# A change to a kernel

A Trainium2 kernel in Tile for eight cores. Each change is traced through the code before it is run; then its result is given, and at the end why.

## The reference

~~~python
import jax, jax.numpy as jnp
from jax import lax
import numpy as np
D_MODEL = 1024
BATCH = 1
SEQ = 1024
DEPTH = 1
CHUNK = 64
MIX_WIDTH = D_MODEL
CONV_WIDTH = MIX_WIDTH // 2
RET_WIDTH = MIX_WIDTH - CONV_WIDTH
RET_HEADS = 4
RET_HEAD_DIM = RET_WIDTH // RET_HEADS
CONV_KERNEL = 31
D_FF = 4 * D_MODEL
ROPE_BASE = 10000.0
EPS = 1e-6
IN_WIDTH = 2 * CONV_WIDTH + 4 * RET_WIDTH
kernel_name = "hybrid_conv_retention_encoder"
def rms_norm(x, g):
    xf = x.astype(jnp.float32)
    y = xf * lax.rsqrt(jnp.mean(xf * xf, axis=-1, keepdims=True) + EPS)
    return (y * g.astype(jnp.float32)).astype(x.dtype)
def layer_norm(x, g, b):
    xf = x.astype(jnp.float32)
    mu = jnp.mean(xf, axis=-1, keepdims=True)
    var = jnp.mean(jnp.square(xf - mu), axis=-1, keepdims=True)
    y = (xf - mu) * lax.rsqrt(var + EPS)
    return (y * g.astype(jnp.float32) + b.astype(jnp.float32)).astype(x.dtype)
def conv_group(u, w_dw, b_dw, ln_g, ln_b):
    a, gate = jnp.split(u, 2, axis=-1)
    h = a * jax.nn.sigmoid(gate)
    h = lax.conv_general_dilated(
        h, w_dw[:, None, :], window_strides=(1,),
        padding=[(CONV_KERNEL - 1, 0)],
        dimension_numbers=("NWC", "WIO", "NWC"),
        feature_group_count=CONV_WIDTH) + b_dw
    h = layer_norm(h, ln_g, ln_b)
    return jax.nn.silu(h)
def rotary(x, cos, sin):
    x1, x2 = jnp.split(x, 2, axis=-1)
    c = cos[None, :, None, :]
    s = sin[None, :, None, :]
    return jnp.concatenate([x1 * c - x2 * s, x1 * s + x2 * c], axis=-1)
def chunk_retention(q, k, v):
    b, s, h, d = q.shape
    n = s // CHUNK
    dt = q.dtype
    q = q.reshape(b, n, CHUNK, h, d)
    k = k.reshape(b, n, CHUNK, h, d)
    v = v.reshape(b, n, CHUNK, h, d)
    log_gamma = jnp.log(1.0 - jnp.exp2(-5.0 - jnp.arange(h, dtype=jnp.float32)))
    idx = jnp.arange(CHUNK, dtype=jnp.float32)
    dist = jnp.abs(idx[:, None] - idx[None, :])
    d_intra = jnp.exp(log_gamma[:, None, None] * dist[None]).astype(dt)
    w_key = jnp.exp(log_gamma[:, None] * (CHUNK - 1 - idx)[None]).astype(dt)
    w_qry = jnp.exp(log_gamma[:, None] * (idx + 1.0)[None]).astype(dt)
    g_chunk = jnp.exp(log_gamma * CHUNK).astype(dt)[None, :, None, None]
    scores = jnp.einsum("bnihd,bnjhd->bnhij", q, k) * d_intra
    o_intra = jnp.einsum("bnhij,bnjhe->bnihe", scores, v)
    kv = jnp.einsum("bnjhd,hj,bnjhe->nbhde", k, w_key, v)
    def step(state, kv_c):
        return state * g_chunk + kv_c, state
    _, s_prev = lax.scan(step, jnp.zeros((b, h, d, d), dt), kv)
    o_inter = jnp.einsum("bnihd,hi,nbhde->bnihe", q, w_qry, s_prev)
    return (o_intra + o_inter).reshape(b, s, h, d)
def retention_group(q, k, v, g, norm_g, cos, sin):
    b, s, _ = q.shape
    q = rotary(q.reshape(b, s, RET_HEADS, RET_HEAD_DIM), cos, sin)
    k = rotary(k.reshape(b, s, RET_HEADS, RET_HEAD_DIM), cos, sin) * (RET_HEAD_DIM ** -0.5)
    v = v.reshape(b, s, RET_HEADS, RET_HEAD_DIM)
    o = chunk_retention(q, k, v)
    o = rms_norm(o, norm_g.reshape(RET_HEADS, RET_HEAD_DIM))
    return o.reshape(b, s, RET_WIDTH) * jax.nn.silu(g)
def setup_float32(seed: int = 0) -> dict:
    key = jax.random.key(0)
    ks = jax.random.split(key, 16)
    f32 = jnp.float32
    nrm = lambda k, shape, scale: jax.random.normal(k, shape, f32) * scale
    return {
        "x": nrm(ks[0], (BATCH, SEQ, D_MODEL), 1.0),
        "norm1_g": 1.0 + nrm(ks[1], (DEPTH, D_MODEL), 0.02),
        "w_in": nrm(ks[2], (DEPTH, D_MODEL, IN_WIDTH), D_MODEL ** -0.5),
        "conv_w": nrm(ks[3], (DEPTH, CONV_KERNEL, CONV_WIDTH), CONV_KERNEL ** -0.5),
        "conv_b": nrm(ks[4], (DEPTH, CONV_WIDTH), 0.02),
        "conv_ln_g": 1.0 + nrm(ks[5], (DEPTH, CONV_WIDTH), 0.02),
        "conv_ln_b": nrm(ks[6], (DEPTH, CONV_WIDTH), 0.02),
        "ret_norm_g": 1.0 + nrm(ks[7], (DEPTH, RET_WIDTH), 0.02),
        "w_out": nrm(ks[8], (DEPTH, MIX_WIDTH, D_MODEL), MIX_WIDTH ** -0.5),
        "norm2_g": 1.0 + nrm(ks[9], (DEPTH, D_MODEL), 0.02),
        "w_ff1": nrm(ks[10], (DEPTH, D_MODEL, D_FF), D_MODEL ** -0.5),
        "w_ff2": nrm(ks[11], (DEPTH, D_FF, D_MODEL), D_FF ** -0.5),
        "final_g": 1.0 + nrm(ks[12], (D_MODEL,), 0.02),
    }
def reference_float32(x, norm1_g, w_in, conv_w, conv_b, conv_ln_g, conv_ln_b, ret_norm_g,
              w_out, norm2_g, w_ff1, w_ff2, final_g):
    s = x.shape[1]
    pos = jnp.arange(s, dtype=jnp.float32)
    inv_freq = ROPE_BASE ** (-jnp.arange(0, RET_HEAD_DIM, 2, dtype=jnp.float32) / RET_HEAD_DIM)
    ang = pos[:, None] * inv_freq[None, :]
    cos = jnp.cos(ang).astype(x.dtype)
    sin = jnp.sin(ang).astype(x.dtype)
    split_at = [2 * CONV_WIDTH + i * RET_WIDTH for i in range(4)]
    for l in range(DEPTH):
        h = rms_norm(x, norm1_g[l])
        u = h @ w_in[l]
        u_conv, q, k, v, g = jnp.split(u, split_at, axis=-1)
        a_out = conv_group(u_conv, conv_w[l], conv_b[l], conv_ln_g[l], conv_ln_b[l])
        b_out = retention_group(q, k, v, g, ret_norm_g[l], cos, sin)
        x = x + jnp.concatenate([a_out, b_out], axis=-1) @ w_out[l]
        h = rms_norm(x, norm2_g[l])
        x = x + jnp.square(jax.nn.relu(h @ w_ff1[l])) @ w_ff2[l]
    return rms_norm(x, final_g)
_first_inputs = setup_float32
def setup_float32(seed=0):
    import zlib
    import numpy as np
    out = dict(_first_inputs(seed))
    spreads = {}
    factors = {'norm1_g': 2.859,
     'conv_b': 15.958,
     'conv_ln_g': 46.488,
     'conv_ln_b': 52.475,
     'ret_norm_g': 20.415,
     'norm2_g': 10.484,
     'final_g': 8.263}
    for name, (base, spread) in spreads.items():
        noise = np.random.default_rng([zlib.crc32(name.encode()), seed]).standard_normal(out[name].shape)
        drawn = base * np.exp(spread * noise) if base else spread * noise
        out[name] = __import__('jax').numpy.asarray(drawn.astype(out[name].dtype))
    for name, factor in factors.items():
        out[name] = (out[name] * factor).astype(out[name].dtype)
    return out
_narrow_inputs = setup_float32
def setup_float32(seed=0):
    out = dict(_narrow_inputs(seed))
    wider = {'conv_ln_g': 4.18, 'conv_ln_b': 3.82, 'ret_norm_g': 3.73, 'final_g': 3.23}
    for name, times in wider.items():
        mean = out[name].mean()
        out[name] = (mean + times * (out[name] - mean)).astype(out[name].dtype)
    return out
_drawn_inputs = setup_float32
def setup_float32(seed=0):
    import zlib
    import numpy as np
    out = dict(_drawn_inputs(seed))
    spreads = {}
    factors = {}
    for name, (base, spread) in spreads.items():
        noise = np.random.default_rng([zlib.crc32(name.encode()), seed]).standard_normal(out[name].shape)
        drawn = base * np.exp(spread * noise) if base else spread * noise
        out[name] = __import__('jax').numpy.asarray(drawn.astype(out[name].dtype))
    for name, factor in factors.items():
        out[name] = (out[name] * factor).astype(out[name].dtype)
    return out
def setup_inputs():
    return {k: jnp.asarray(v).astype(jnp.bfloat16) for k, v in setup_float32(0).items()}
def reference(**inputs):
    out = reference_float32(**{k: v.astype(jnp.float32) for k, v in inputs.items()})
    return jax.tree.map(lambda v: v.astype(jnp.bfloat16), out)
~~~

## The kernel

This version passes the check below.

~~~python
import numpy as np
import ml_dtypes
import concourse.bass as bass
from concourse import mybir
from concourse.libnrt import (
    get_dma_mask_from_physical,
    logical_to_physical_core_id,
    PhysicalAddress,
)
BF = mybir.dt.bfloat16
F32 = mybir.dt.float32
ALU = mybir.AluOpType
ACTF = mybir.ActivationFunctionType
ENG = mybir.EngineType
EPS = 1e-6
S, D, H, HD = 1024, 1024, 4, 128
NT = 31
P = 128
FF_LOC = 2048
PH = ((0, 64, 2, 0), (64, 32, 4, 512), (96, 32, 4, 768))
def input_shard_spec():
    return {
        "w_ff1": (None, None, "hbm"),
        "w_ff2": (None, "hbm", None),
    }
TA = 128 + 64 + 16 + 24 + 62
TB = 512 + 512 + 256
def _block(r):
    return r ^ 1
def _tables():
    pos = np.arange(S, dtype=np.float64)
    inv = 10000.0 ** (-np.arange(0, HD, 2, dtype=np.float64) / HD)
    ang = pos[:, None] * inv[None, :]
    lg = np.log(1.0 - np.exp2(-5.0 - np.arange(H, dtype=np.float64)))
    gq = np.exp(lg[None, :] * (pos[:, None] - 512.0))
    gk = np.exp(-lg[None, :] * (pos[:, None] - 512.0)) * HD ** -0.5
    j = np.arange(P)[:, None]
    i = np.arange(P)[None, :]
    ta = np.zeros((8, P, TA))
    tb = np.zeros((8, P, TB))
    for r in range(8):
        par = r % 2
        blk = _block(r)
        blocks = (blk, blk ^ 1)
        heads = (2 * par, 2 * par + 1)
        cs, sn = [], []
        for gt in (gk, gq):
            for b in blocks:
                rows = slice(b * P, (b + 1) * P)
                for h in heads:
                    cs.append(np.cos(ang[rows]) * gt[rows, h : h + 1])
                    sn.append(np.sin(ang[rows]) * gt[rows, h : h + 1])
        dm = []
        for h in heads:
            same = (j // 64) == (i // 64)
            dm.append(np.where(i >= j, 1.0, np.where(same, np.exp(2.0 * lg[h] * (j - i)), 0.0)))
        tb[r] = np.concatenate(cs + sn + dm, axis=1)
        mask = np.zeros((P, 16))
        for q in range(4):
            mask[:, q] = float(q < r // 2)
        mask[0:32, 8] = float(blocks[0] > 0)
        mask[32:64, 8] = float(blocks[1] > 0)
        mask[:, 9] = blk % 2
        mask[:, 10] = 1 - blk % 2
        own = [2 * par, 2 * par + 1, 2 - 2 * par, 3 - 2 * par]
        order = list(range(8)) + [8 + g * 4 + o for g in range(3) for o in own]
        perm = np.zeros((P, 24))
        for c, o in enumerate(order):
            perm[o, c] = 1.0
        sel = np.zeros((P, 62))
        for a in range(2):
            for t in range(NT):
                sel[t * 4 + 2 * par + a, a * NT + t] = 0.5
        ta[r] = np.concatenate([np.eye(P), np.tile(np.eye(64), (2, 1)), mask, perm, sel], axis=1)
    f = ml_dtypes.bfloat16
    return ta.reshape(8 * P, TA).astype(f), tb.reshape(8 * P, TB).astype(f)
def _peer(arm, rank):
    base = arm.logical - arm.logical % 8
    phys = logical_to_physical_core_id(base + rank, arm.node_id_4, trn_type="TRN2")
    pa = PhysicalAddress.from_phys(phys % 128, node_id=arm.node_id_4)
    mask = get_dma_mask_from_physical(arm.pa.phys, pa.phys)
    return pa, mask
def kernel(tc, ins, outs):
    nc = tc.nc
    out = outs[0]
    V, A, G, T = nc.vector, nc.scalar, nc.gpsimd, nc.tensor
    MUL, ADD, SUB = ALU.mult, ALU.add, ALU.subtract
    groups = [list(range(8))]
    ta_np, tb_np = _tables()
    taba = nc.inline_tensor(ta_np, name="taba")
    tabb = nc.inline_tensor(tb_np, name="tabb")
    pid = nc.partition_id()
    par = pid % 2
    npar = (pid + 1) % 2
    row0 = (pid // 2) * 256 + npar * P
    prow0 = pid * P
    halo0 = (((pid // 2) * 2 + npar + 7) % 8) * P + 96
    phalo0 = ((pid + 7) % 8) * P + 96
    x = ins["x"]
    w_in = ins["w_in"][0]
    def gate(ins_, *after):
        for a in after:
            tc.add_manual_dep(
                ins_.ins,
                a.ins.name,
                mybir.DependencyInfo(mybir.DependencyClass.Sync, mybir.DependencyReason.DATA),
                reason="load after",
            )
    from contextlib import ExitStack
    with ExitStack() as es:
        es.enter_context(nc.allow_low_precision("bf16 matmul operands"))
        wp = es.enter_context(tc.tile_pool(name="wp", bufs=1))
        sp = es.enter_context(tc.tile_pool(name="sp", bufs=1))
        rp = es.enter_context(tc.tile_pool(name="rp", bufs=2))
        pm = es.enter_context(tc.tile_pool(name="pm", bufs=8, space=bass.MemoryType.PSUM))
        def bank(name):
            return pm.tile([P, 512], F32, name=name, tag="mm")
        def tbank(name):
            return pm.tile([P, 8, P], BF, name=name, tag="mm")
        def S_(shape, name, dt=BF, tag=None):
            return sp.tile(shape, dt, name=name, tag=tag or name)
        sall = S_([P, 8, 256], "sall")
        crecv = S_([P, 256], "crecv")
        rrecv = S_([P, 2, P], "rrecv")
        hpar = S_([P, 8, P], "hpar")
        fpar = S_([P, D], "fpar")
        gat = [[S_([P, 4, D // PH[j][2]], f"gat{b}{j}") for j in range(3 - (b == 0))] for b in range(2)]
        gat[0].append(nc.dram_tensor("gat02", (4, PH[2][1], D), BF, kind="Internal"))
        es.enter_context(
            tc.manual_schedule(engines={ENG.PE, ENG.Activation, ENG.DVE, ENG.SP, ENG.Pool})
        )
        ca = S_([P, TA], "ca")
        cb = S_([P, TB], "cb")
        xo = S_([P, 2, D], "xo")
        xh = S_([64, D], "xh")
        n1r = S_([8, P], "n1r")
        prow = S_([20, P], "prow")
        cbr = S_([1, 256], "cbr")
        cwr = S_([124, P], "cwr")
        wkv = wp.tile([P, 8, 2, 256], BF, name="wkv", tag="wkv")
        wq = wp.tile([P, 8, 256], BF, name="wq")
        wg = wp.tile([P, 8, 256], BF, name="wg")
        wag = wp.tile([P, 8, 2, 256], BF, name="wag", tag="wag")
        wo = wp.tile([P, 8, D], BF, name="wo")
        w1 = wp.tile([P, 8, FF_LOC], BF, name="w1")
        w2 = wp.tile([P, 16, D], BF, name="w2")
        ld = nc.sync.dma_start
        ld(out=xo[:, 1], in_=x[0, bass.ds(prow0, P), :])
        nc.scalar.dma_start(out=ca[:], in_=taba[bass.ds(pid * P, P), :])
        nc.scalar.dma_start(out=n1r[:], in_=ins["norm1_g"].rearrange("o (a c) -> (o a) c", c=P))
        ld(out=xo[:, 0], in_=x[0, bass.ds(row0, P), :])
        wkv_src = w_in[:, 1536:2560].rearrange("(k p) (t c) -> p k t c", p=P, c=512)
        for k0, k1 in ((0, 2), (2, 4), (4, 8)):
            for t in range(2):
                ld(out=wkv[:, k0:k1, t], in_=wkv_src[:, k0:k1, t, bass.ds(par * 256, 256)])
        ld(out=xh[0:32], in_=x[0, bass.ds(halo0, 32), :])
        ld(out=xh[32:64], in_=x[0, bass.ds(phalo0, 32), :])
        ld(out=wq[:], in_=w_in[:, 1024:1536].rearrange("(k p) c -> p k c", p=P)[:, :, bass.ds(par * 256, 256)])
        ld(out=cwr[:], in_=ins["conv_w"].rearrange("o t (a c) -> (o t a) c", c=P))
        ld(out=cb[:], in_=tabb[bass.ds(pid * P, P), :])
        wag_src = w_in[:, 0:1024].rearrange("(k p) (t c) -> p k t c", p=P, c=512)
        for t in (1, 0):
            ld(out=wag[:, :, t], in_=wag_src[:, :, t, bass.ds(par * 256, 256)])
        ld(out=wg[:], in_=w_in[:, 2560:3072].rearrange("(k p) c -> p k c", p=P)[:, :, bass.ds(par * 256, 256)])
        for k, (nm, n) in enumerate([("norm2_g", 8), ("conv_ln_g", 4), ("conv_ln_b", 4), ("ret_norm_g", 4)]):
            o = [0, 8, 12, 16][k]
            ld(out=prow[o : o + n, :], in_=ins[nm].rearrange("o (a c) -> (o a) c", c=P))
        ld(out=cbr[:], in_=ins["conv_b"][:, bass.ds(par * 256, 256)])
        cosT = cb[:, 0:512].rearrange("p (h c) -> p h c", c=64)
        sinT = cb[:, 512:1024].rearrange("p (h c) -> p h c", c=64)
        dm = cb[:, 1024:1280].rearrange("p (h c) -> p h c", c=P)
        ident = ca[:, 0:128]
        r64 = ca[:, 128:192]
        msk = ca[:, 192:208]
        perm = ca[0:20, 208:228]
        selw = ca[0:124, 232:294]
        zer = S_([P, 512], "zer")
        V.memset(zer[:], 0.0)
        warm = S_([P, 1], "warm", F32)
        V.memset(warm[:], 0.0)
        A.activation(warm[:], warm[:], ACTF.Silu)
        onesb = S_([P, P], "onesb")
        V.memset(onesb[:], 1.0)
        ones1 = S_([1, P], "ones1")
        V.memset(ones1[:], 1.0)
        mh = S_([P, 4], "mh", F32)
        V.memset(mh[:], -0.5)
        def rsq(dst, src, n=1):
            G.tensor_scalar(dst, src, EPS, None, ADD)
            G.tensor_tensor(dst, dst, mh[0 : dst.shape[0], 0:n], ALU.pow)
        def sumsq(junk, src, scale, acc):
            V.scalar_tensor_tensor(junk, src, scale, src, MUL, MUL, accum_out=acc)
        with tc.collective(
            replica_groups=groups,
            shared_outs=[t[:] for t in (sall, crecv, rrecv, hpar, fpar, *gat[0], *gat[1])],
            sems=14,
        ) as cc:
            s_state, s_c, s_r, s_h, *s_more = cc.sems
            s_f, s_g = s_more[0:4], s_more[4:10]
            def to_peer(*sends):
                for arm in tc.SwitchCoreId(engines=[ENG.Pool], n=128):
                    pa, mask = _peer(arm, (arm.logical % 8) ^ 1)
                    for dst, src, sem in sends:
                        cc.remote_dma(dst, src, remote_sem=sem, pid=pa.pnc, routing_id=pa.rid, dma_engine_mask=mask)
                    for dst, src, sem in sends:
                        cc.wait_inc(sem, mask.bit_count(), acquire=[dst])
            pwm = bank("pwm")
            for _ in range(6):
                T.matmul(pwm[:], zer[:, 0:P], zer[:], start=True, stop=True)
            xg = S_([P, 8, 320], "xg")
            xg4 = xg[:].rearrange("p k (b c) -> p k b c", b=2)
            ss1 = S_([P, 2], "ss1", F32)
            r1 = S_([P, 2], "r1", F32)
            junk = S_([P, D], "junk")
            g1 = S_([P, 8], "g1", F32)
            tp1 = bank("tp1")
            tx = [[tbank("tx"), tbank("tx")] for _ in range(2)]
            for b in (1, 0):
                for k in range(8):
                    T.transpose(tx[b][k // 4][:, k % 4, :], xo[:, b, k * P : (k + 1) * P], ident)
                if b == 1:
                    T.matmul(tp1[:, 0:8], n1r[:], ident[0:8, 0:8], start=True, stop=True)
                    V.tensor_copy(g1[:], tp1[:, 0:8])
                    A.activation(junk[:], xo[:, 1], ACTF.Square, scale=1.0 / 32, accum_out=ss1[:, 1:2])
                for q in range(2):
                    ks = slice(4 * q, 4 * q + 4)
                    if b and q:
                        for k in range(4, 8):
                            A.activation(xg4[:, k, b, 32:160], tx[b][1][:, k % 4, :], ACTF.Copy, scale=g1[:, k : k + 1])
                    else:
                        V.tensor_tensor(
                            xg4[:, ks, b, 32:160], tx[b][q][:, 0:4, :], g1[:, ks].unsqueeze(2).to_broadcast([P, 4, P]), MUL
                        )
            A.activation(junk[:], xo[:, 0], ACTF.Square, scale=1.0 / 32, accum_out=ss1[:, 0:1])
            rsq(r1[:], ss1[:], 2)
            mskf = S_([P, 16], "mskf", F32)
            V.tensor_copy(mskf[:], msk)
            ssh = S_([64, 1], "ssh", F32)
            A.activation(junk[0:64, :], xh[:], ACTF.Square, scale=1.0 / 32, accum_out=ssh[:])
            rh = S_([64, 1], "rh", F32)
            rsq(rh[:], ssh[:])
            G.tensor_tensor(rh[:], rh[:], mskf[0:64, 8:9], MUL)
            wT = S_([P, 2, NT], "wT")
            w64 = S_([P, 2, NT, 64], "w64")
            def w64_build(ct):
                G.tensor_tensor(
                    w64[:, ct],
                    r64.unsqueeze(1).to_broadcast([P, NT, 64]),
                    wT[:, ct].unsqueeze(2).to_broadcast([P, NT, 64]),
                    MUL,
                )
            kq = S_([P, 8, P], "kq")
            rot = S_([P, 8, P], "rot")
            tA = S_([P, 8, P], "tA")
            tB = S_([P, 8, P], "tB")
            vb = S_([P, 4, P], "vb")
            def rotary(sl):
                q4 = kq[:, sl].rearrange("p h (t c) -> p h t c", t=2)
                a4 = tA[:, sl].rearrange("p h (t c) -> p h t c", t=2)
                b4 = tB[:, sl].rearrange("p h (t c) -> p h t c", t=2)
                o4 = rot[:, sl].rearrange("p h (t c) -> p h t c", t=2)
                c3, s3 = cosT[:, sl], sinT[:, sl]
                V.tensor_tensor(a4, q4, c3.unsqueeze(2).to_broadcast([P, 4, 2, 64]), MUL)
                V.tensor_tensor(b4[:, :, 0, :], q4[:, :, 1, :], s3, MUL)
                V.tensor_tensor(b4[:, :, 1, :], q4[:, :, 0, :], s3, MUL)
                V.tensor_tensor(o4[:, :, 0, :], a4[:, :, 0, :], b4[:, :, 0, :], SUB)
                V.tensor_tensor(o4[:, :, 1, :], a4[:, :, 1, :], b4[:, :, 1, :], ADD)
            def flat(ap):
                return ap.rearrange("p a c -> p (a c)")
            pkv = [bank("pkv"), bank("pkv")]
            for k0 in (0, 4):
                for b in (1, 0):
                    for k in range(k0, k0 + 4):
                        T.matmul(
                            pkv[b][:],
                            xg[:, k, b * 160 + 32 : b * 160 + 160],
                            wkv[:, k].rearrange("p t c -> p (t c)"),
                            start=k == 0,
                            stop=k == 7,
                        )
            for b in (1, 0):
                A.activation(flat(kq[:, 2 * b : 2 * b + 2]), pkv[b][:, 0:256], ACTF.Copy, scale=r1[:, b : b + 1])
                V.tensor_scalar(flat(vb[:, 2 * b : 2 * b + 2]), pkv[b][:, 256:512], r1[:, b : b + 1], None, MUL)
            th = tbank("th")
            for k in range(8):
                T.transpose(th[:, k, 0:64], xh[:, k * P : (k + 1) * P], ident[0:64, 0:64])
            tp2 = bank("tp2")
            T.matmul(tp2[:, 0:62], cwr[:], selw, start=True, stop=True)
            V.tensor_copy(wT[:].rearrange("p a t -> p (a t)"), tp2[:, 0:62])
            w64_build(0)
            w64_build(1)
            rotary(slice(0, 4))
            V.tensor_tensor(
                xg4[:, :, :, 0:32],
                th[:, :, 0:64].rearrange("p k (b c) -> p k b c", b=2),
                g1[:].unsqueeze(2).unsqueeze(3).to_broadcast([P, 8, 2, 32]),
                MUL,
            )
            dg = S_([P, 2, 2, P], "dg")
            dgh = S_([64, 2, 64], "dgh")
            for b in range(2):
                V.tensor_scalar(dg[:, 0, b], ident, r1[:, b : b + 1], None, MUL)
                V.scalar_tensor_tensor(dg[:, 1, b], ident, r1[:, b : b + 1], dg[:, 0, b], MUL, SUB)
            V.tensor_scalar(dgh[:, 0], ident[0:64, 0:64], rh[:], None, MUL)
            V.scalar_tensor_tensor(dgh[:, 1], ident[0:64, 0:64], rh[:], dgh[:, 0], MUL, SUB)
            pq = [bank("pq0"), bank("pq1")]
            for b in range(2):
                for k in range(8):
                    T.matmul(
                        pq[b][:, 0:256], xg[:, k, b * 160 + 32 : b * 160 + 160], wq[:, k, :], start=k == 0, stop=k == 7
                    )
                A.activation(flat(kq[:, 4 + 2 * b : 6 + 2 * b]), pq[b][:, 0:256], ACTF.Copy, scale=r1[:, b : b + 1])
            pS = bank("pS")
            pT = bank("pT")
            for h in range(2):
                for b in range(2):
                    T.matmul(
                        pT[:, h * P : (h + 1) * P], rot[:, 2 * b + h, :], vb[:, 2 * b + h, :], start=b == 0, stop=b == 1
                    )
            for c in range(4):
                T.matmul(pS[:, c * P : (c + 1) * P], rot[:, c, :], vb[:, c, :], start=True, stop=True)
            st_mine = S_([P, 256], "st_mine")
            A.activation(st_mine[:], pT[:, 0:256], ACTF.Copy)
            inc_s = cc.remote_dma_broadcast_einops(
                sall[:], st_mine[:], remote_sem=s_state, repeat="R p f -> S p R f"
            )
            trig_s = cc.last_trigger
            cc.wait_inc(s_state, inc_s, acquire=[sall[:]])
            for a, base in ((2, 512), (3, 512), (0, 0), (1, 0)):
                off = (par if a % 2 == 0 else npar) * 256 + base
                d = ld(
                    out=wo[:, 2 * a : 2 * a + 2, :],
                    in_=ins["w_out"][0][bass.ds(off, 256), :].rearrange("(k p) c -> p k c", p=P),
                )
                gate(d, trig_s)
            w1s = ins["w_ff1"][0].rearrange("(k p) c -> p k c", p=P)
            w2s = ins["w_ff2"][0].rearrange("(k p) c -> p k c", p=P)
            for f in range(1):
                ld(out=w1[:, :, f * 512 : (f + 1) * 512], in_=w1s[:, :, f * 512 : (f + 1) * 512])
            mI = S_([P, 4, P], "mI")
            G.tensor_tensor(
                mI[:], ident.unsqueeze(1).to_broadcast([P, 4, P]), msk[:, 0:4].unsqueeze(2).to_broadcast([P, 4, P]), MUL
            )
            rotary(slice(4, 8))
            sS = S_([P, 512], "sS")
            A.activation(sS[:], pS[:], ACTF.Copy)
            hT = S_([P, 2, 320], "hT")
            rbc = S_([P, 320], "rbc", F32)
            def inproj(ct, half):
                ps = bank("pag")
                for k in range(8):
                    T.matmul(
                        ps[:, 0:320], wag[:, k, half, ct * P : (ct + 1) * P], xg[:, k, :], start=k == 0, stop=k == 7
                    )
                return ps
            qkT = S_([P, 8, P], "qkT")
            for ct in range(2):
                pgt = inproj(ct, 1)
                pa_ = inproj(ct, 0)
                if ct == 0:
                    pr = bank("pr")
                    pr3 = pr[:, 0:320].rearrange("p (b c) -> p b c", b=2)
                    for part in range(2):
                        T.matmul(pr3[:, :, 32:160], onesb[:], dg[:, part], start=part == 0, stop=part == 1)
                    for part in range(2):
                        T.matmul(
                            pr3[:, :, 0:32],
                            onesb[0:64, :],
                            dgh[:, part].rearrange("p (b c) -> p b c", b=2),
                            start=part == 0,
                            stop=part == 1,
                        )
                    A.activation(rbc[:], pr[:, 0:320], ACTF.Copy)
                    tqk = tbank("tqk")
                    for h in range(8):
                        T.transpose(tqk[:, h, :], rot[:, h, :], ident)
                gg = rp.tile([P, 320], BF, name="gg")
                aa = rp.tile([P, 320], BF, name="aa")
                tg = rp.tile([P, 320], BF, name="tg")
                V.tensor_tensor(gg[:], pgt[:, 0:320], rbc[:], MUL)
                A.activation(tg[:], gg[:], ACTF.Tanh, scale=0.5)
                V.tensor_tensor(aa[:], pa_[:, 0:320], rbc[:], MUL)
                V.scalar_tensor_tensor(hT[:, ct, :], tg[:], 1.0, aa[:], ADD, MUL)
                if ct == 0:
                    A.activation(flat(qkT[:]), flat(tqk[:]), ACTF.Copy)
            pst0 = bank("pst0")
            for q in range(4):
                T.matmul(
                    pst0[:, 0:256],
                    mI[:, q, :],
                    sall[:, bass.ds(par + 2 * q, 1), :].rearrange("p a c -> p (a c)"),
                    start=q == 0,
                    stop=q == 3,
                )
            psc = bank("psc")
            for c in range(4):
                T.matmul(psc[:, c * P : (c + 1) * P], qkT[:, c, :], qkT[:, 4 + c, :], start=True, stop=True)
            tpar = bank("tpar")
            T.matmul(tpar[:, 0:20], prow[:], perm, start=True, stop=True)
            st0 = S_([P, 2, 256], "st0")
            sm = S_([P, 4, P], "sm")
            V.tensor_tensor(
                sm[:].rearrange("p (b h) c -> p b (h c)", b=2),
                psc[:].rearrange("p (b h c) -> p b (h c)", b=2, c=P),
                flat(dm).unsqueeze(1).to_broadcast([P, 2, 256]),
                MUL,
            )
            for b in range(2):
                V.scalar_tensor_tensor(
                    st0[:, b], sS[:, 256 - b * 256 : 512 - b * 256], mskf[:, 9 + b : 10 + b], pst0[:, 0:256], MUL, ADD
                )
            parc = S_([P, 20], "parc", F32)
            V.tensor_copy(parc[:], tpar[:, 0:20])
            g2, lng, lnb, rg = (parc[:, a:b] for a, b in ((0, 8), (8, 12), (12, 16), (16, 20)))
            cpar = S_([P, 2, 2, 256], "cpar")
            csend = S_([P, 256], "csend")
            bst = S_([P, 3, 6], "bst", F32)
            mv = S_([P, 2], "mv", F32)
            def taps(ct):
                pcv = [bank("pcv"), bank("pcv")]
                h3 = hT[:, ct].rearrange("p (b c) -> p b c", b=2)
                for t in range(NT):
                    for i in range(2):
                        jj = t % 2
                        T.matmul(
                            pcv[i][64 * jj : 64 * jj + 64, 0:256],
                            w64[64 * i : 64 * i + 64, ct, t, :],
                            h3[64 * i : 64 * i + 64, :, 2 + t : 2 + t + P],
                            start=t < 2,
                            stop=t >= NT - 2,
                            skip_group_check=True,
                        )
                A.activation(cpar[:, ct, 0], pcv[0][:, 0:256], ACTF.Copy)
                V.tensor_copy(cpar[:, ct, 1], pcv[1][:, 0:256])
            def conv_rows(ct):
                pcs = bank("pcs")
                T.matmul(
                    pcs[:, 0:256].rearrange("p (b c) -> p b c", b=2),
                    ones1[:],
                    cbr[:, ct * P : (ct + 1) * P].unsqueeze(1).to_broadcast([1, 2, P]),
                    start=True,
                    stop=False,
                    skip_group_check=True,
                )
                for b in (1, 0):
                    for i in range(2):
                        o = b * P + i * 64
                        T.matmul(
                            pcs[:, o : o + 64],
                            cpar[:, ct, i, b * P : b * P + P],
                            r64,
                            start=False,
                            stop=True,
                            skip_group_check=True,
                        )
                A.activation(csend[:, ct * P : (ct + 1) * P], pcs[:, P : 2 * P], ACTF.Copy)
                return pcs
            taps(0)
            po = bank("po")
            for c in (2, 3, 0, 1):
                T.matmul(po[:, c * P : (c + 1) * P], sm[:, c, :], vb[:, c, :], start=True, stop=False)
                T.matmul(
                    po[:, c * P : (c + 1) * P],
                    qkT[:, 4 + c, :],
                    st0[:, c // 2, (c % 2) * P : (c % 2 + 1) * P],
                    start=False,
                    stop=True,
                )
            sso = S_([P, 4], "sso", F32)
            for c in range(4):
                pc_ = po[:, c * P : (c + 1) * P]
                A.activation(junk[:, 0:P], pc_, ACTF.Square, scale=HD ** -0.5, accum_out=sso[:, c : c + 1])
            ro = S_([P, 4], "ro", F32)
            rsq(ro[:], sso[:], 4)
            gs = S_([P, 4, P], "gs")
            yr = S_([P, 4, P], "yr")
            ty = [tbank("ty0"), tbank("ty1")]
            rsend = S_([P, 2, P], "rsend")
            rown = S_([P, 2, P], "rown")
            def grows(b, pg, k0, k1):
                for k in range(k0, k1):
                    T.matmul(
                        pg[:, 0:256], xg[:, k, b * 160 + 32 : b * 160 + 160], wg[:, k, :], start=k == 0, stop=k == 7
                    )
            def gated(b, pg):
                A.activation(flat(gs[:, 2 * b : 2 * b + 2]), pg[:, 0:256], ACTF.Silu, scale=r1[:, b : b + 1])
                for c in (2 * b, 2 * b + 1):
                    V.scalar_tensor_tensor(
                        yr[:, c, :], po[:, c * P : (c + 1) * P], ro[:, c : c + 1], gs[:, c, :], MUL, MUL
                    )
            def ret_turn(b):
                for h in range(2):
                    T.transpose(ty[b][:, h, :], yr[:, 2 * b + h, :], ident)
            def ret_cols(b, dst):
                if b == 1:
                    V.tensor_tensor(dst[:], ty[b][:, 0:2, :], rg[:, 0:2].unsqueeze(2).to_broadcast([P, 2, P]), MUL)
                else:
                    for h in range(2):
                        A.activation(dst[:, h, :], ty[b][:, h, :], ACTF.Copy, scale=rg[:, h : h + 1])
            pg1 = bank("pg1")
            grows(1, pg1, 0, 8)
            gated(1, pg1)
            taps(1)
            pcs0 = conv_rows(0)
            ret_turn(1)
            ret_cols(1, rsend)
            V.bn_stats(bst[:, 0], pcs0[:, 0:P])
            pcs1 = conv_rows(1)
            V.bn_stats(bst[:, 1], pcs1[:, 0:P])
            to_peer((rrecv[:], rsend[:], s_r), (crecv[:], csend[:], s_c))
            pg0 = [bank("pg0"), bank("pg0")]
            for h in range(2):
                for k in range(8):
                    T.matmul(
                        pg0[h][:, 0:P], xg[:, k, 32:160], wg[:, k, h * P : (h + 1) * P], start=k == 0, stop=k == 7
                    )
            bn_i = V.bn_stats(bst[:, 2], crecv[:])
            for f in range(1, 3):
                d = ld(out=w1[:, :, f * 512 : (f + 1) * 512], in_=w1s[:, :, f * 512 : (f + 1) * 512])
                gate(d, bn_i)
            V.bn_aggr(mv[:], bst[:].rearrange("p a c -> p (a c)"))
            lrs = S_([P, 1], "lrs", F32)
            V.tensor_scalar(lrs[:], mv[:, 1:2], EPS, None, ADD)
            G.tensor_tensor(lrs[:], lrs[:], mh[:, 0:1], ALU.pow)
            for h in range(2):
                A.activation(gs[:, h, :], pg0[h][:, 0:P], ACTF.Silu, scale=r1[:, 0:1])
            for c in range(2):
                V.scalar_tensor_tensor(yr[:, c, :], po[:, c * P : (c + 1) * P], ro[:, c : c + 1], gs[:, c, :], MUL, MUL)
            pw = [bank("pw0"), bank("pw1")]
            def wout(n, src, kk, start=False, stop=False):
                for a in range(len(kk)):
                    for c in range(4):
                        T.matmul(
                            pw[n][:, c * P : (c + 1) * P],
                            wo[:, kk[a], (4 * n + c) * P : (4 * n + c + 1) * P],
                            src[:, a, :],
                            start=start and a + c == 0,
                            stop=stop and a == len(kk) - 1,
                            skip_group_check=True,
                        )
            def residual(n, start=False):
                for c in range(4):
                    T.matmul(
                        pw[n][:, c * P : (c + 1) * P],
                        xo[:, 0, (4 * n + c) * P : (4 * n + c + 1) * P],
                        ident,
                        start=start and c == 0,
                        stop=False,
                        skip_group_check=True,
                    )
            residual(0, start=True)
            wout(0, rrecv, (6, 7))
            wout(1, rrecv, (6, 7), start=True)
            residual(1)
            ret_turn(0)
            ret_cols(0, rown)
            zc = S_([P, 4, P], "zc")
            V.tensor_scalar(zc[:, 0, :], pcs0[:, 0:P], mv[:, 0:1], lrs[:], SUB, MUL)
            V.tensor_scalar(zc[:, 1, :], pcs1[:, 0:P], mv[:, 0:1], lrs[:], SUB, MUL)
            V.tensor_scalar(flat(zc[:, 2:4]), crecv[:], mv[:, 0:1], lrs[:], SUB, MUL)
            tz = [tbank("tz0"), tbank("tz1")]
            yTc = S_([P, 4, P], "yTc")
            wout(0, rown, (4, 5))
            for ct in range(4):
                T.transpose(tz[ct // 2][:, ct % 2, :], zc[:, ct, :], ident)
            for ct in range(4):
                A.activation(
                    yTc[:, ct, :], tz[ct // 2][:, ct % 2, :], ACTF.Silu, scale=lng[:, ct : ct + 1], bias=lnb[:, ct : ct + 1]
                )
            wout(1, rown, (4, 5))
            for n, a in ((0, 0), (0, 1), (1, 0), (0, 2), (0, 3), (1, 1), (1, 2), (1, 3)):
                wout(n, yTc[:, a : a + 1], (a,), stop=a == 3)
            hT2 = S_([P, 8, P], "hT2")
            x2T = S_([P, 8, P], "x2T", tag="tA")
            x2 = S_([P, D], "x2")
            def gain2(n, c0, c1):
                V.tensor_tensor(
                    hT2[:, 4 * n + c0 : 4 * n + c1, :],
                    pw[n][:, c0 * P : c1 * P].rearrange("p (c r) -> p c r", r=P),
                    g2[:, 4 * n + c0 : 4 * n + c1].unsqueeze(2).to_broadcast([P, c1 - c0, P]),
                    MUL,
                )
            gain2(0, 0, 4)
            gain2(1, 0, 2)
            for c in (2, 3):
                A.activation(hT2[:, 4 + c, :], pw[1][:, c * P : (c + 1) * P], ACTF.Copy, scale=g2[:, 4 + c : 5 + c])
            to_peer((hpar[:], hT2[:], s_h))
            A.activation(flat(x2T[:, 0:4]), pw[0][:], ACTF.Copy)
            x2_i = V.tensor_copy(flat(x2T[:, 4:8]), pw[1][:])
            d = ld(out=w1[:, :, 1536:2048], in_=w1s[:, :, 1536:2048])
            gate(d, x2_i)
            for f in range(4):
                d = ld(out=w2[:, 4 * f : 4 * f + 4], in_=w2s[:, 4 * f : 4 * f + 4])
                gate(d, x2_i)
            fg = S_([P, 768], "fg")
            for g, c0, c1, n in ((2, 0, 512, 64), (4, 512, 768, 32)):
                for h in range(g):
                    ld(
                        out=fg[n * h : n * h + n, c0:c1],
                        in_=ins["final_g"][h * (c1 - c0) : (h + 1) * (c1 - c0)].unsqueeze(0).to_broadcast([n, c1 - c0]),
                    )
            cmb = S_([P, 4, 32], "cmb", F32)
            G.tensor_tensor(
                cmb[:],
                r64[:, 0:32].unsqueeze(1).to_broadcast([P, 4, 32]),
                r64[:, 32:64].unsqueeze(1).to_broadcast([P, 4, 32]),
                ADD,
            )
            epst = S_([P, 1], "epst", F32)
            G.memset(epst[:], EPS)
            ss2 = S_([P, 3], "ss2", F32)
            sw2 = S_([P, 1], "sw2", F32)
            r2 = S_([P, 3], "r2", F32)
            def swap(dst, src, n=64):
                for p0 in range(0, P, n):
                    p1 = p0 ^ n
                    V.tensor_copy(dst[p0 : p0 + n], src[p1 : p1 + n])
            hid = wp.tile([P, 2, 16, P], BF, name="hid", tag="wkv")
            src = (hT2, hpar)
            def ff1(b, q, parts=1):
                pf = bank("pf")
                n = 8 // parts
                for k0 in range(0, 8, n):
                    for f in range(4 * q, 4 * q + 4):
                        for k in range(k0, k0 + n):
                            T.matmul(
                                pf[:, (f % 4) * P : (f % 4 + 1) * P],
                                w1[:, k, f * P : (f + 1) * P],
                                src[b][:, k, :],
                                start=k == 0 and (parts == 1 or f % 4 == 0),
                                stop=k == 7,
                                skip_group_check=parts > 1,
                            )
                rl = rp.tile([P, 512], BF, name="rl")
                A.activation(rl[:], pf[:], ACTF.Relu)
                V.tensor_tensor(
                    hid[:, bass.ds((npar, par)[b], 1), 4 * q : 4 * q + 4, :].rearrange("p b f c -> p (b f c)"),
                    rl[:],
                    rl[:],
                    MUL,
                )
            ff1(0, 0, 2)
            ff1(0, 1)
            tx2 = [tbank("tx2"), tbank("tx2")]
            for j, (row0, n, g, off) in enumerate(PH):
                kn = 8 // g
                k0 = 2 * (j // 2)
                for k in range(kn):
                    for h in range(g):
                        T.transpose(
                            tx2[min(j, 1)][n * h : n * h + n, k0 + k, :], x2T[:, kn * h + k, row0 : row0 + n], ident
                        )
            for i in range(2):
                V.tensor_copy(x2[:, 512 * i : 512 * i + 512], flat(tx2[i][:, 0:4]))
            for j, (row0, n, g, off) in enumerate(PH):
                A.activation(
                    junk[:, 0 : D // g], x2[:, off : off + D // g], ACTF.Square, scale=1.0 / 32, accum_out=ss2[:, j : j + 1]
                )
            for b, q in ((1, 0), (1, 1), (0, 2), (1, 2), (0, 3), (1, 3)):
                ff1(b, q)
            CH = (
                (((0, 512),), ((0, 256),), ((0, 256),)),
                (((0, 512),), ((0, 256),), ((0, 160), (160, 96))),
            )
            A.activation(warm[:], warm[:], ACTF.Sqrt)
            pcb = bank("pcb")
            cmb_ = cmb[:].rearrange("p a c -> p (a c)")
            T.matmul(pcb[:, 4:6], cmb_, ss2[:, 1:3], start=True, stop=True)
            swap(sw2, ss2[:, 0:1])
            V.scalar_tensor_tensor(r2[:, 0:1], ss2[:, 0:1], EPS, sw2[:], ADD, ADD)
            V.tensor_scalar(r2[:, 1:3], pcb[:, 4:6], EPS, None, ADD)
            V.reciprocal(r2[:], r2[:])
            pps = [[[], [], []], [[], [], []]]
            for b, j in ((0, 0), (1, 0), (0, 1), (0, 2), (1, 1), (1, 2)):
                row0, n, g, off = PH[j]
                for n0, nn in CH[b][j]:
                    pp = bank("pp")
                    for f in range(16):
                        for h in range(g):
                            c0 = D // g * h + n0
                            T.matmul(
                                pp[n * h : n * h + n, 0:nn],
                                hid[:, b, f, row0 : row0 + n],
                                w2[:, f, c0 : c0 + nn],
                                start=f == 0,
                                stop=f == 15,
                                skip_group_check=True,
                            )
                    pps[b][j].append(pp)
            yp = wp.tile([P, D], F32, name="yp", tag="wag")
            fs = [S_([P, D // PH[j][2]], f"fs{j}", tag=("mI", "tB", "qkT")[j]) for j in range(3)]
            fin = [S_([P, D // PH[j][2]], f"fin{j}", tag=("zer", "sm", "kq")[j]) for j in range(3)]
            rsb = [S_([P, 8], f"rsb{j}", F32) for j in range(3)]
            def arrivals(arm, b):
                base = arm.logical - arm.logical % 8
                tot = 0
                for o in range(8):
                    if _block(o) % 2 != b:
                        continue
                    srcp = logical_to_physical_core_id(base + o, arm.node_id_4, trn_type="TRN2")
                    tot += get_dma_mask_from_physical(srcp % 128, arm.pa.phys).bit_count()
                return tot
            for arm in tc.SwitchCoreId(engines=[ENG.PE, ENG.Pool, ENG.DVE, ENG.Activation, ENG.SP], n=128):
                r = arm.logical % 8
                own = _block(r) % 2
                peer_pa, peer_mask = _peer(arm, r ^ 1)
                first_pa, first_mask = _peer(arm, 0)
                def chunk(b, j, c):
                    n0, nn = CH[b][j][c]
                    return slice(PH[j][3] + n0, PH[j][3] + n0 + nn), nn
                def send_sums(b, j, c=0):
                    n0, nn = CH[b][j][c]
                    ns, _ = chunk(b, j, c)
                    i_ = A.activation(fs[j][:, n0 : n0 + nn], pps[b][j][c][:, 0:nn], ACTF.Copy)
                    cc.remote_dma(
                        fpar[:, ns],
                        fs[j][:, n0 : n0 + nn],
                        remote_sem=s_f[j + c],
                        pid=peer_pa.pnc,
                        routing_id=peer_pa.rid,
                        dma_engine_mask=peer_mask,
                    )
                    return i_
                def arrived(b):
                    for j in range(3):
                        for c in range(len(CH[b][j])):
                            ns, nn = chunk(b, j, c)
                            cc.wait_inc(s_f[j + c], peer_mask.bit_count(), acquire=[fpar[:, ns]])
                def psum_part(b, j, c=0):
                    ns, nn = chunk(b, j, c)
                    V.scalar_tensor_tensor(yp[:, ns], pps[b][j][c][:, 0:nn], r2[:, j : j + 1], x2[:, ns], MUL, ADD)
                def total(b, j, c=0):
                    ns, nn = chunk(b, j, c)
                    V.scalar_tensor_tensor(yp[:, ns], fpar[:, ns], r2[:, j : j + 1], yp[:, ns], MUL, ADD)
                    acc = rsb[j][:, c : c + 1]
                    if c == 0:
                        A.activation(junk[:, ns], yp[:, ns], ACTF.Square, scale=1.0 / 32, accum_out=acc)
                    else:
                        V.scalar_tensor_tensor(junk[:, ns], yp[:, ns], 1.0 / D, yp[:, ns], MUL, MUL, accum_out=acc)
                def inv_rms(b, j):
                    t = rsb[j]
                    if PH[j][2] == 2 or b == 0:
                        swap(t[:, 3:4], t[:, 0:1])
                        V.scalar_tensor_tensor(t[:, 4:5], t[:, 0:1], EPS * 2 / PH[j][2], t[:, 3:4], ADD, ADD)
                        if PH[j][2] == 2:
                            A.activation(t[:, 6:7], t[:, 4:5], ACTF.Sqrt)
                        else:
                            swap(t[:, 5:6], t[:, 4:5], 32)
                            A.activation(t[:, 6:7], t[:, 4:5], ACTF.Sqrt, bias=t[:, 5:6])
                    else:
                        nc_ = len(CH[b][j])
                        for c in range(nc_):
                            T.matmul(
                                pcb[:, j : j + 1],
                                cmb_,
                                t[:, c : c + 1],
                                start=c == 0,
                                stop=c == nc_ - 1,
                            )
                        A.activation(t[:, 6:7], pcb[:, j : j + 1], ACTF.Sqrt, bias=epst[:])
                def finish(b, j):
                    o, w = PH[j][3], D // PH[j][2]
                    f0 = min(o, 512)
                    rs = rsb[j][:, 7:8]
                    V.reciprocal(rs, rsb[j][:, 6:7])
                    V.scalar_tensor_tensor(fin[j][:], yp[:, o : o + w], rs, fg[:, f0 : f0 + w], MUL, MUL)
                    cc.remote_dma(
                        gat[0][2][r // 2].rearrange("r (g c) -> g r c", g=PH[j][2])
                        if (b, j) == (0, 2)
                        else gat[b][j][:, r // 2, :],
                        fin[j][:],
                        remote_sem=s_g[3 * b + j],
                        pid=first_pa.pnc,
                        routing_id=first_pa.rid,
                        dma_engine_mask=first_mask,
                    )
                def store(b, j, pool=0):
                    row0, n, g, off = PH[j]
                    cc.wait_inc(s_g[3 * b + j], arrivals(arm, b), acquire=[gat[b][j][:]])
                    if (b, j) == (0, 2):
                        dst = out[0].rearrange("(q t r) c -> t q r c", t=2, r=P)
                        nc.sync.dma_start(out=dst[b, :, row0 : row0 + n], in_=gat[b][j][:])
                        return
                    dst = out[0].rearrange("(q t r) (g c) -> t g r q c", t=2, r=P, g=g)
                    for h in range(g):
                        eng = nc.gpsimd if h >= g - pool else nc.sync
                        eng.dma_start(out=dst[b, h][row0 : row0 + n], in_=gat[b][j][n * h : n * h + n])
                if own == 0:
                    arrived(0)
                    psum_part(0, 0)
                    total(0, 0)
                    inv_rms(0, 0)
                    finish(0, 0)
                    send_sums(1, 0)
                    psum_part(0, 1)
                    total(0, 1)
                    inv_rms(0, 1)
                    finish(0, 1)
                    psum_part(0, 2)
                    send_sums(1, 1)
                    total(0, 2)
                    send_sums(1, 2, 0)
                    send_sums(1, 2, 1)
                    inv_rms(0, 2)
                    finish(0, 2)
                else:
                    arrived(1)
                    send_sums(0, 0)
                    psum_part(1, 0)
                    send_sums(0, 1)
                    total(1, 0)
                    inv_rms(1, 0)
                    finish(1, 0)
                    send_sums(0, 2)
                    psum_part(1, 1)
                    total(1, 1)
                    psum_part(1, 2, 0)
                    total(1, 2, 0)
                    inv_rms(1, 1)
                    psum_part(1, 2, 1)
                    total(1, 2, 1)
                    inv_rms(1, 2)
                    finish(1, 1)
                    finish(1, 2)
                    if r == 0:
                        store(0, 0)
                        store(1, 0)
                        store(0, 1)
                        store(0, 2)
                        store(1, 1, 1)
                        store(1, 2, 2)
~~~

## The check

Each version is built for the chip and then run in the instruction-level simulator with its race detector on. The run must end, and the outputs must be finite and agree with the reference within bounds. A version can fail by a data race, a semaphore race, a deadlock, NaN or inf, wrong values, a read of memory that it has not written, or a refusal by the build. The simulator fills memory that was never written with NaN and refuses most reads of bytes that still belong to an earlier tile. Tile gives a tile its slot at its first write; tiles of one tag take their slots in the order in which the code first writes them, while other ready work may be reordered; a deadlock over slots is found when the kernel is built. The race detector takes semaphore waits and drains, with what follows from them, as order. Queue order serves between TensorE's matmuls and transposes, except in the row-tile case below; on another engine it does not order a compute instruction's write after an earlier compute instruction's read, whatever the distance. It also counts as data races, when nothing orders them, two engines on one PSUM bank and 32-partition quadrant, reads included; two matmuls from different row tiles of one tiling mode into one bank and quadrant; and two Pool instructions in which different Q7 cores both read or both write the same 16 partitions, the cores being counted from each operand's start partition. A wait on an engine's compute instruction covers its earlier compute instructions. Most reads of SBUF or PSUM bytes last written under another tensor's name are refused, padding included.

## Change 1, to the kernel above

~~~diff
--- before.py
+++ after.py
@@ -120,7 +120,7 @@
         def S_(shape, name, dt=BF, tag=None):
             return sp.tile(shape, dt, name=name, tag=tag or name)
         sall = S_([P, 8, 256], "sall")
-        crecv = S_([P, 256], "crecv")
+        crecv = S_([P, 152], "crecv", F32)
         rrecv = S_([P, 2, P], "rrecv")
         hpar = S_([P, 8, P], "hpar")
         fpar = S_([P, D], "fpar")
@@ -192,7 +192,7 @@
             V.scalar_tensor_tensor(junk, src, scale, src, MUL, MUL, accum_out=acc)
         with tc.collective(
             replica_groups=groups,
-            shared_outs=[t[:] for t in (sall, crecv, rrecv, hpar, fpar, *gat[0], *gat[1])],
+            shared_outs=[t[:] for t in (sall, rrecv, hpar, fpar, *gat[0], *gat[1])] + [crecv[:, 0:140]],
             sems=14,
         ) as cc:
             s_state, s_c, s_r, s_h, *s_more = cc.sems
@@ -413,8 +413,10 @@
             V.tensor_copy(parc[:], tpar[:, 0:20])
             g2, lng, lnb, rg = (parc[:, a:b] for a, b in ((0, 8), (8, 12), (12, 16), (16, 20)))
             cpar = S_([P, 2, 2, 256], "cpar")
-            csend = S_([P, 256], "csend")
-            bst = S_([P, 3, 6], "bst", F32)
+            csend = S_([P, 140], "csend", F32)
+            crows = csend[:, 0:128].bitcast(BF)
+            def stats(t, c0, ct):
+                return t[:, c0 + 6 * ct : c0 + 6 * ct + 6]
             mv = S_([P, 2], "mv", F32)
             def taps(ct):
                 pcv = [bank("pcv"), bank("pcv")]
@@ -453,7 +455,7 @@
                             stop=True,
                             skip_group_check=True,
                         )
-                A.activation(csend[:, ct * P : (ct + 1) * P], pcs[:, P : 2 * P], ACTF.Copy)
+                A.activation(crows[:, ct * P : (ct + 1) * P], pcs[:, P : 2 * P], ACTF.Copy)
                 return pcs
             taps(0)
             po = bank("po")
@@ -504,21 +506,22 @@
             pcs0 = conv_rows(0)
             ret_turn(1)
             ret_cols(1, rsend)
-            V.bn_stats(bst[:, 0], pcs0[:, 0:P])
+            V.bn_stats(stats(csend, 128, 0), pcs0[:, P : 2 * P])
             pcs1 = conv_rows(1)
-            V.bn_stats(bst[:, 1], pcs1[:, 0:P])
-            to_peer((rrecv[:], rsend[:], s_r), (crecv[:], csend[:], s_c))
+            V.bn_stats(stats(csend, 128, 1), pcs1[:, P : 2 * P])
+            to_peer((rrecv[:], rsend[:], s_r), (crecv[:, 0:140], csend[:], s_c))
+            V.bn_stats(stats(crecv, 140, 0), pcs0[:, 0:P])
+            V.bn_stats(stats(crecv, 140, 1), pcs1[:, 0:P])
             pg0 = [bank("pg0"), bank("pg0")]
             for h in range(2):
                 for k in range(8):
                     T.matmul(
                         pg0[h][:, 0:P], xg[:, k, 32:160], wg[:, k, h * P : (h + 1) * P], start=k == 0, stop=k == 7
                     )
-            bn_i = V.bn_stats(bst[:, 2], crecv[:])
+            bn_i = V.bn_aggr(mv[:], crecv[:, 128:152])
             for f in range(1, 3):
                 d = ld(out=w1[:, :, f * 512 : (f + 1) * 512], in_=w1s[:, :, f * 512 : (f + 1) * 512])
                 gate(d, bn_i)
-            V.bn_aggr(mv[:], bst[:].rearrange("p a c -> p (a c)"))
             lrs = S_([P, 1], "lrs", F32)
             V.tensor_scalar(lrs[:], mv[:, 1:2], EPS, None, ADD)
             G.tensor_tensor(lrs[:], lrs[:], mh[:, 0:1], ALU.pow)
@@ -551,18 +554,19 @@
             residual(0, start=True)
             wout(0, rrecv, (6, 7))
             wout(1, rrecv, (6, 7), start=True)
+            ret_turn(0)
             residual(1)
-            ret_turn(0)
             ret_cols(0, rown)
             zc = S_([P, 4, P], "zc")
             V.tensor_scalar(zc[:, 0, :], pcs0[:, 0:P], mv[:, 0:1], lrs[:], SUB, MUL)
             V.tensor_scalar(zc[:, 1, :], pcs1[:, 0:P], mv[:, 0:1], lrs[:], SUB, MUL)
-            V.tensor_scalar(flat(zc[:, 2:4]), crecv[:], mv[:, 0:1], lrs[:], SUB, MUL)
+            V.tensor_scalar(flat(zc[:, 2:4]), crecv[:, 0:128].bitcast(BF), mv[:, 0:1], lrs[:], SUB, MUL)
             tz = [tbank("tz0"), tbank("tz1")]
             yTc = S_([P, 4, P], "yTc")
-            wout(0, rown, (4, 5))
             for ct in range(4):
                 T.transpose(tz[ct // 2][:, ct % 2, :], zc[:, ct, :], ident)
+                if ct == 1:
+                    wout(0, rown, (4, 5))
             for ct in range(4):
                 A.activation(
                     yTc[:, ct, :], tz[ct // 2][:, ct % 2, :], ACTF.Silu, scale=lng[:, ct : ct + 1], bias=lnb[:, ct : ct + 1]
~~~

### Trace

**Step 1. The diff, hunk by hunk.**
- (a) `crecv` goes from [P,256] BF (512 B per partition) to [P,152] F32 (608 B).
- (b) `shared_outs` now lists `crecv[:, 0:140]`, last, in place of `crecv[:]`.
- (c) `csend` becomes [P,140] F32. `bst` goes; `crows` (a BF view of columns 0:128) and `stats()` appear.
- (d) `conv_rows` writes `crows` instead of `csend`.
- (e) Two `bn_stats` on `pcs*[:, P:2P]` go into `csend`, two on `pcs*[:, 0:P]` go into `crecv[:, 140:152]` after `to_peer`; the send targets `crecv[:, 0:140]`.
- (f) `bn_i` is now `bn_aggr` over `crecv[:, 128:152]`; the old `bn_aggr` is removed.
- (g) `ret_turn(0)` moves ahead of `residual(1)`.
- (h) `zc[:, 2:4]` reads `crecv[:, 0:128].bitcast(BF)`.
- (i) `wout(0, rown, (4, 5))` moves between the `tz0` and `tz1` transposes.

**Step 2. Layout of the sent row.** Do the halves meet or overlap? `crows` covers 128 F32 columns = 512 B = 256 bf16. `conv_rows(0)` fills bf16 0:128, `conv_rows(1)` fills 128:256. `stats(csend, 128, 0)` is 128:134 and `stats(csend, 128, 1)` is 134:140. All 140 columns are therefore written before `to_peer`, which sends `csend[:]` into a 140-column destination. The shapes agree, and 560 B is sent per partition inside a 608 B row. No unwritten byte is sent.

**Step 3. Bytes of bf16 carried as F32.** Could the pairs look like NaN? An fp32 whose upper half is a finite bf16 has a finite exponent. Source and destination are both F32, so there is no cast and the copy keeps the bits. The receiver reads them back through the same kind of view: [P,256] bf16 from `crecv[:, 0:128]`, and `flat(zc[:, 2:4])` is [P,256]. The dtypes start on legal offsets (0, 512 and 560 B).

**Step 4. Whose statistics arrive?** Each core computes its 256 channels for two row blocks: columns 0:P of `pcs` belong to its own block, P:2P to the peer's. The message carries the peer's block, as `A.activation(crows..., pcs[:, P : 2 * P])` shows. The sent statistics are taken from `pcs0[:, P : 2 * P]` and `pcs1[:, P : 2 * P]`, the same block. The local ones use 0:P. At the receiver, 128:140 holds the other core's 256 channels for this core's rows and 140:152 this core's own 256. Together that is 512 channels of the right rows.

**Step 5. The aggregate.** Previously three records of 6 covered 128, 128 and 256 elements: 18 columns. Now there are four records of 128 elements: 24 columns, 128:152. Record order does not matter to a mean or variance, and the equal counts sum to 512. The sent half is now measured before bf16 rounding; the difference is rounding-sized. `mv` is still [P,2], and `lrs` reads `mv[:, 1:2]` after it. `bst` has no remaining use in the printed code.

**Step 6. Order between arrival and reads.** Does `bn_aggr` wait for the remote bytes? `to_peer` issues `cc.wait_inc(sem, mask.bit_count(), acquire=[dst])` with dst = `crecv[:, 0:140]`, so columns 128:140 are acquired there. The reader overlaps that range and the ranges of the two local `bn_stats`; the dependencies follow from the overlap, and semaphores are generated for both. The `zc` read of 0:128 lies within the acquired range too. The increment count still comes from the engine mask, not from the payload size, so `s_c` sees the same increments.

**Step 7. Local write beside a remote write.** V writes `crecv[:, 140:152]` (bytes 560:608) while the peer may be writing bytes 0:560. Is this a race? The byte ranges are disjoint, and the shared range was narrowed to 0:140, so the local columns are not part of what peers may write. Even if the tracker treated the whole tile as one, V would only wait after Pool's arrival wait, and neither the send on this core nor that on the peer needs these two `bn_stats`: both sends need `csend` and `rsend` only. No cycle arises. The tile keeps the name `crecv`, so the read across 128:152 crosses no other name.

**Step 8. PSUM conflicts from the new readers.** In `conv_rows(0)`, A reads `pcs0[:, P:2P]`; V's `bn_stats` now reads the same columns, later also 0:P. Two engines on one bank collide even when reading. Both accesses go to the same tile, so Tile serialises them at bank level. PE has finished `pcs0` by data dependency, and `conv_rows(1)` writes another bank. `pcs0` and `pcs1` stay live until `zc`, as their V reads require. Each `bn_stats` has one fp32 PSUM input and a 4-byte SBUF output, legal for VectorE.

**Step 9. Same-engine reads on V.** `bn_stats` into `crecv[:, 140:152]` is followed by `bn_aggr` reading it. The Trainium skill's VectorE page warns that the pipeline drain does not make this safe without a semaphore. Tile tracks the overlap on `crecv` and emits it; the section is not in `tile_critical`.

**Step 10. The gates.** `gate(d, bn_i)` uses `.ins` of a V instruction, now `bn_aggr`. The w1 loads write `w1[:, :, 512:1536]`, first needed by `ff1(0, 1)`, far later. `bn_aggr` waits on nothing that depends on those loads.

**Step 11. Moving `ret_turn(0)`.** First writes of the `mm` tag: `pw0`, `pw1` (`wout(1, rrecv, (6, 7), start=True)` precedes it), `ty0`, `tz0`, `tz1`. That order is the same as before. At `ty0`, possible holders are `po`, `pcs0`, `pcs1`, `pw0`, `pw1` and the two `pg0`: seven, and `ty1` is released by `ret_cols(1, rsend)`. `ty0` waits for `yr[:, 0:2]`, which needs V past `bn_aggr` and A's Silu; neither needs `residual(1)`. By then `po` and `pg0` are on their last readers, so `tz0` and `tz1` find slots as well.

The transposes go to `ty0`'s own bank. Their clearing of bits is limited to that bank, so the open sum in `pw1`, resumed by `residual(1)` with `start=False`, keeps its bits.

**Step 12. Moving `wout(0, rown)`.** After the transposes of ct 0 and 1 into `tz0`, `wout` accumulates into `pw0`, then ct 2 and 3 go into `tz1`. It needs `rown`, written by A in `ret_cols(0, rown)` from `ty0`, ahead of the `yTc` Silus in A's queue. A's first Silu waits on `tz0`, which PE has already issued; the third waits on `tz1`, behind `wout`, which needs only earlier A work. No cycle. `pw0` still gets its final `stop` from the `yTc` rounds, and its start remains in `residual(0, start=True)`.

**Step 13. Space and views.** `crecv` grows 96 B and `csend` 48 B, and `bst` frees 72 B: the change is negligible. `crows` is taken before the tile's first write, as `xg4` is; a view needs no slot.

**Step 14. Weighing.** No fault was found. The riskiest new access is `V.bn_aggr(mv[:], crecv[:, 128:152])`, which joins remote and local bytes in one read; `acquire=[dst]` on `crecv[:, 0:140]`, together with the tracked `bn_stats` writes to 140:152, closes it. Residual doubt lies with the builder accepting a partial tile in `shared_outs` and the bitcast views, which the printed lines do not decide. The forecast is a pass.

Verdict before the run: it passes the check (chance of passing: 84 in 100).

### Result

The version passed the check.

## Why change 1 passed

A near version produced NaN or inf:

~~~text
concourse.bass_interp.WorkerFailure: Worker process crashed during simulation: 1 (exit code 1), 2 (exit code 1), 3 (exit code 1), 4 (exit code 1), 5 (exit code 1), 6 (exit code 1), 7 (exit code 1), 8 (exit code 1)
Worker 1 raised bass_rust.NonfiniteError: csend_425 has 3 nan elements, 0.008370535714285714%
(The other workers' errors are in this exception's `raised`, and on stderr.)
~~~

From that version to this one (the hunks that bear on the fault; 3 others are left out):

~~~diff
--- before.py
+++ after.py
@@ -121,5 +121,5 @@
             return sp.tile(shape, dt, name=name, tag=tag or name)
         sall = S_([P, 8, 256], "sall")
-        crecv = S_([P, 304], "crecv")
+        crecv = S_([P, 152], "crecv", F32)
         rrecv = S_([P, 2, P], "rrecv")
         hpar = S_([P, 8, P], "hpar")
@@ -414,7 +414,8 @@
             g2, lng, lnb, rg = (parc[:, a:b] for a, b in ((0, 8), (8, 12), (12, 16), (16, 20)))
             cpar = S_([P, 2, 2, 256], "cpar")
-            csend = S_([P, 280], "csend")
+            csend = S_([P, 140], "csend", F32)
+            crows = csend[:, 0:128].bitcast(BF)
             def stats(t, c0, ct):
-                return t[:, c0 + 12 * ct : c0 + 12 * ct + 12].bitcast(F32)
+                return t[:, c0 + 6 * ct : c0 + 6 * ct + 6]
             mv = S_([P, 2], "mv", F32)
             def taps(ct):
@@ -455,5 +456,5 @@
                             skip_group_check=True,
                         )
-                A.activation(csend[:, ct * P : (ct + 1) * P], pcs[:, P : 2 * P], ACTF.Copy)
+                A.activation(crows[:, ct * P : (ct + 1) * P], pcs[:, P : 2 * P], ACTF.Copy)
                 return pcs
             taps(0)
@@ -506,10 +507,10 @@
             ret_turn(1)
             ret_cols(1, rsend)
-            V.bn_stats(stats(csend, 256, 0), pcs0[:, P : 2 * P])
+            V.bn_stats(stats(csend, 128, 0), pcs0[:, P : 2 * P])
             pcs1 = conv_rows(1)
-            V.bn_stats(stats(csend, 256, 1), pcs1[:, P : 2 * P])
-            to_peer((rrecv[:], rsend[:], s_r), (crecv[:, 0:280], csend[:], s_c))
-            V.bn_stats(stats(crecv, 280, 0), pcs0[:, 0:P])
-            V.bn_stats(stats(crecv, 280, 1), pcs1[:, 0:P])
+            V.bn_stats(stats(csend, 128, 1), pcs1[:, P : 2 * P])
+            to_peer((rrecv[:], rsend[:], s_r), (crecv[:, 0:140], csend[:], s_c))
+            V.bn_stats(stats(crecv, 140, 0), pcs0[:, 0:P])
+            V.bn_stats(stats(crecv, 140, 1), pcs1[:, 0:P])
             pg0 = [bank("pg0"), bank("pg0")]
             for h in range(2):
~~~

The place most likely to break is the packing of two dtypes into one buffer: bf16 conv rows and F32 records from `bn_stats`. The message counts NaN in `csend`. Its 0.00837% is 3 / 35,840, and 128 × 280 = 35,840, so the near version's whole bf16 tensor was judged element by element, likely when the send read it.

There `csend` was `S_([P, 280], "csend")`, and `stats` wrote F32 through `.bitcast(F32)` into columns 256:280. Each F32 became two bf16 elements. The half holding low mantissa bits can have the pattern of a bf16 NaN. All 280 columns had been written.

In the passing version `csend = S_([P, 140], "csend", F32)` lets the records be read as F32. The rows go in through `crows = csend[:, 0:128].bitcast(BF)`; an F32 made of two finite bf16 values takes its exponent from one of them, so it cannot be NaN or inf. `crecv` is F32 too, so the copy casts nothing.

The rule is a finiteness check of most operands read, in the dtype of the view through which each is read, for the send's `csend[:]` the declared one. The message's percentage fits the count of bf16 elements in `csend`; the message does not state the rule in words. The stray NaN patterns would be harmless to a plain same-dtype copy on a chip (not run).

The trace in hindsight. Step 3 decided it: "An fp32 whose upper half is a finite bf16 has a finite exponent". It did not ask the reverse, F32 stored as bf16, which is what failed nearby. Step 7 is false where it says "V would only wait after Pool's arrival wait": `cc.wait_inc` here lacks `block_collective=True`, so it executes nothing on Pool; this core's later accesses to the acquired buffer wait for the count. Its conclusion stands through the disjoint ranges, bytes 0:560 and 560:608. Step 14 ranked `bn_aggr` as riskiest; the near run points to the typing of `csend`. The pass settles step 14's doubt about the partial tile in `shared_outs` and the bitcast views, for the simulator.

To carry over. When a message packs F32 and bf16 into one buffer, check that every element is finite in the dtype of each view through which it is read, which for a read without a bitcast, as the send's here, is the buffer's declared dtype: bf16 pairs viewed as F32 stay finite if each value is, while F32 halves viewed as bf16 need not.
